# A change to a kernel

A Trainium2 kernel in Tile. Each change is traced through the code before it is run; then its result is given, and at the end why.

## The inputs

From the reference program:

~~~python
D_MODEL = 1024
BATCH = 1
SEQ = 2048
DEPTH = 1
MIX_WIDTH = D_MODEL
ATT_WIDTH = MIX_WIDTH // 2
POOL_WIDTH = MIX_WIDTH - ATT_WIDTH
HEAD_DIM = 64
N_Q_HEADS = ATT_WIDTH // HEAD_DIM
N_KV_HEADS = 2
Q_PER_KV = N_Q_HEADS // N_KV_HEADS
KV_WIDTH = N_KV_HEADS * HEAD_DIM
Q_BLOCK = 128
GRID_W = 64
AXIS_ROPE_DIM = HEAD_DIM // 2
ROPE_THETA = 10000.0
POOL_WINDOWS = (2, 4, 8, 16)
N_POOL_GROUPS = len(POOL_WINDOWS)
POOL_GROUP_DIM = POOL_WIDTH // N_POOL_GROUPS
IN_PROJ_WIDTH = ATT_WIDTH + 2 * KV_WIDTH + POOL_WIDTH
D_FF = 2816
CONV_W = 3
N_MOD = 6
EPS = 1e-6
kernel_name = "hybrid_gqa_pool_convffn_adaln_block"
_drawn_inputs = setup_inputs
def setup_inputs(seed: int = 0) -> dict:
    key = jax.random.key(seed)
    ks = jax.random.split(key, 16)
    f32 = jnp.float32
    nrm = lambda k, shape, s: jax.random.normal(k, shape, f32) * s
    return {
        "x": nrm(ks[0], (BATCH, SEQ, D_MODEL), 1.0),
        "c": nrm(ks[1], (BATCH, D_MODEL), 1.0),
        "w_ada": nrm(ks[2], (DEPTH, D_MODEL, N_MOD * D_MODEL), 0.5 * D_MODEL ** -0.5),
        "b_ada": nrm(ks[3], (DEPTH, N_MOD * D_MODEL), 0.01),
        "norm1_g": 1.0 + nrm(ks[4], (DEPTH, D_MODEL), 0.02),
        "w_in": nrm(ks[5], (DEPTH, D_MODEL, IN_PROJ_WIDTH), D_MODEL ** -0.5),
        "q_norm_g": 1.0 + nrm(ks[6], (DEPTH, HEAD_DIM), 0.02),
        "k_norm_g": 1.0 + nrm(ks[7], (DEPTH, HEAD_DIM), 0.02),
        "w_pool": nrm(ks[8], (DEPTH, N_POOL_GROUPS, POOL_GROUP_DIM, POOL_GROUP_DIM), POOL_GROUP_DIM ** -0.5),
        "pool_scale": 1.0 + nrm(ks[9], (DEPTH, POOL_WIDTH), 0.1),
        "w_out": nrm(ks[10], (DEPTH, MIX_WIDTH, D_MODEL), MIX_WIDTH ** -0.5),
        "norm2_g": 1.0 + nrm(ks[11], (DEPTH, D_MODEL), 0.02),
        "w_up": nrm(ks[12], (DEPTH, D_MODEL, 2 * D_FF), D_MODEL ** -0.5),
        "conv_w": nrm(ks[13], (DEPTH, CONV_W, 2 * D_FF), CONV_W ** -0.5),
        "conv_b": nrm(ks[14], (DEPTH, 2 * D_FF), 0.01),
        "w_down": nrm(ks[15], (DEPTH, D_FF, D_MODEL), D_FF ** -0.5),
    }
def setup_inputs(seed=0):
    import zlib
    import numpy as np
    out = dict(_drawn_inputs(seed))
    spreads = {}
    factors = {'b_ada': 5.252,
     'norm1_g': 8.0,
     'q_norm_g': 8.0,
     'k_norm_g': 8.0,
     'pool_scale': 2.97,
     'norm2_g': 8.0,
     'conv_b': 34.441}
    for name, (base, spread) in spreads.items():
        noise = np.random.default_rng([zlib.crc32(name.encode()), seed]).standard_normal(out[name].shape)
        drawn = base * np.exp(spread * noise) if base else spread * noise
        out[name] = __import__('jax').numpy.asarray(drawn.astype(out[name].dtype))
    for name, factor in factors.items():
        out[name] = (out[name] * factor).astype(out[name].dtype)
    return out
~~~

## The kernel

This version passes the check below. Parts that the changes do not touch are left out, as marked.

~~~python
from contextlib import ExitStack
import numpy as np
import concourse.bass as bass
import concourse.tile as tile
from concourse import mybir
from concourse.masks import make_identity
from concourse._compat import with_exitstack
F32 = mybir.dt.float32
F32R = mybir.dt.float32r
BF16 = mybir.dt.bfloat16
AF = mybir.ActivationFunctionType
ALU = mybir.AluOpType
AX = mybir.AxisListType
PSUM = bass.MemoryType.PSUM
P = 128
T = 2048
D = 1024
KD = D // P
NH = 8
HD = 64
NKV = 2
NG = 4
D_FF = 2816
NF = D_FF // P
EPS = 1e-6
BT = 256
NB = T // BT
QC = 512
NC = T // QC
NKT = T // P
HT = 1024
SL = 342
def step(gen, n=1):
    for _ in range(n):
        try:
            next(gen)
        except StopIteration:
            return False
    return True
class InOrder:
    def __init__(self, tc, eng):
        self.tc, self.eng = tc, eng
    def __getattr__(self, name):
        fn = getattr(self.eng, name)
        return lambda *a, **k: self.tc.keep_in_program_order(fn(*a, **k))
def drain(gen):
    for _ in gen:
        pass
@with_exitstack
def hybrid_block(ctx: ExitStack, tc: tile.TileContext, x, c, w_ada, b_ada, norm1_g, w_in,
# ... lines 51 to 53 left out
    V, S, G, PE, SP = nc.vector, nc.scalar, nc.gpsimd, nc.tensor, nc.sync
# ... lines 55 to 60 left out
    def rows(v):
        return v.rearrange("(a p) -> a p", p=P)
    q_scr = tc.dram_tile([NH, P, T], F32, name="q_scr")
    k_scr = tc.dram_tile([2, NKV, P, T], F32, name="k_scr")
# ... lines 65 to 72 left out
    const = ctx.enter_context(tc.tile_pool(name="const", bufs=1))
    ident = const.tile([P, P], F32, name="ident")
    make_identity(nc, ident)
    identr = const.tile([P, P], F32R, name="identr")
    V.tensor_copy(out=identr, in_=ident)
    ones = const.tile([P, P], F32, name="ones")
    G.memset(ones, 1.0)
    onesz = const.tile([P, 192], F32, name="onesz")
    G.memset(onesz, 0.0)
    G.memset(onesz[:, 64:128], 1.0)
    onesr = const.tile([P, 192], F32R, name="onesr")
    V.tensor_copy(out=onesr, in_=onesz)
    mhalf = const.tile([P, 16], F32, name="mhalf")
    G.memset(mhalf, -0.5)
    cols = const.tile([P, 256], F32, name="cols")
    mod_c = const.tile([P, 4, KD], F32, name="mod_c")
    mx0 = const.tile([P, 4, 4], F32, name="mx0")
    CC, CB, CN1, CN2, CPS, CCB, CW = 0, 8, 56, 64, 72, 76, 128
    def wcol(tap, j):
        n = tap * 44 + j
        return cols[:, CW + n:CW + n + 1] if n < 128 else cols[:, 120 + n - 128:121 + n - 128]
    def rstd_of(pool, ss, n, inv):
        r = pool.tile([P, n], F32, tag=f"rstd{n}", name="rstd", bufs=2)
        G.tensor_scalar(out=r, in0=ss, scalar1=inv, scalar2=EPS, op0=ALU.mult, op1=ALU.add)
        G.tensor_tensor(out=r, in0=r, in1=mhalf[:, 0:n], op=ALU.pow)
        return r
    with tc.tile_pool(name="p1", bufs=1) as p1, \
            tc.tile_pool(name="ps1", bufs=1, space=PSUM) as ps1:
        wi_hi, wi_lo = ([p1.tile([P, KD, n], F32R, name=f"wi_{nm}{n}") for n in (768, 512)]
                        for nm in ("hi", "lo"))
        def wcols(w, c0, n):
            return w[0][:, :, c0:c0 + n] if c0 < 768 else w[1][:, :, c0 - 768:c0 - 768 + n]
        rows_c = p1.tile([P, 2, BT], F32, tag="hf", name="rows_c", bufs=2)[0:8, 0, 0:P]
        SP.dma_start(out=rows_c, in_=rows(c[0]))
        tpc = ps1.tile([P, 512], F32, tag="tp", name="tpcc", bufs=2)
        PE.transpose(out=tpc[:, 0:8], in_=rows_c, identity=ident[0:8, 0:8])
        cact = const.tile([P, KD], F32, name="cact")
        S.activation(out=cact, in_=tpc[:, 0:8], func=AF.Silu)
        rows_a = p1.tile([P, P], F32, tag="rows", name="rows_a", bufs=2)
# ... lines 112 to 119 left out
        rows_b = p1.tile([P, P], F32, tag="rows", name="rows_b", bufs=2)
        SP.dma_start(out=rows_b, in_=cw[0:128])
        tp = ps1.tile([P, 512], F32, tag="tp", name="tpc", bufs=2)
        PE.transpose(out=tp[:, 0:128], in_=rows_a, identity=ident)
        PE.transpose(out=tp[:, 128:256], in_=rows_b, identity=ident)
        V.tensor_copy(out=cols, in_=tp[:, 0:256])
        g10 = p1.tile([P, 10, HD], F32, name="g10")
        qkrow = p1.tile([P, P], F32, tag="rows", name="qkrow", bufs=2)[0:1, :]
        SP.dma_start(out=qkrow[:, 0:64], in_=q_norm_g.unsqueeze(0))
        SP.dma_start(out=qkrow[:, 64:128], in_=k_norm_g.unsqueeze(0))
        gq = ps1.tile([P, 512], F32, tag="tp", name="gq", bufs=2)
# ... lines 131 to 133 left out
        PO = InOrder(tc, PE)
        def big(tag):
            t = p1.tile([P, KD, BT], F32R, tag=tag, name=f"big_{tag}", bufs=2).bitcast(F32)
            t = t.rearrange("p k t -> p (k t)")
            return [t[:, 0:D], t[:, D:2 * D]]
        def small(tag, shape, dtype=F32R, bufs=1):
            t = p1.tile(shape, dtype, tag=tag, name=f"small_{tag}", bufs=bufs)
            if dtype is F32R:
                t = t.bitcast(F32)
            if len(shape) == 3:
                t = t.rearrange("p a b -> p (a b)")
            elif len(shape) == 4:
                t = t.rearrange("p a b c -> p (a b c)")
            return t[:, 0:D]
        BG = V
        def gen_acc(sec, acc, stage, ahead=2, eng=V):
            was = []
            def load(k):
                if k < KD:
                    was.append(stage())
                    SP.dma_start(out=was[k], in_=w_ada[k * P:(k + 1) * P, sec * D:(sec + 1) * D])
# ... lines 155 to 166 left out
        def mod_col(sec, slot, acc):
            ps = ps1.tile([P, 512], F32, tag="pu", name=f"mc{sec}", bufs=2)
            for j in range(KD):
                PE.matmul(ps[:, j:j + 1], acc[:, j * P:(j + 1) * P], ones[:, 0:1], start=True, stop=True)
            tc.keep_in_program_order(
                V.tensor_tensor(out=mod_c[:, slot], in0=ps[:, 0:KD],
                                in1=cols[:, CB + 8 * sec:CB + 8 * sec + 8], op=ALU.add))
        def mod_scale(slot, cn):
            V.scalar_tensor_tensor(out=mod_c[:, slot], in0=mod_c[:, slot], scalar=1.0,
                                   in1=cols[:, cn:cn + 8], op0=ALU.add, op1=ALU.mult)
        def new_acc(sec):
            return p1.tile([P, D], F32, tag="macc", name=f"macc{sec}", bufs=1)
        def stage():
            return p1.tile([P, D], F32, tag="stage", name="stage", bufs=2)
        def gen_col(sec, slot, cn=None):
            acc = new_acc(sec)
            yield from gen_acc(sec, acc, stage, eng=BG)
            for _ in range(4):
                yield
            mod_col(sec, slot, acc)
            if cn is not None:
                mod_scale(slot, cn)
            yield
        def gen_row(sec, slot):
# ... lines 191 to 196 left out
            for n in range(2):
                ps = ps1.tile([P, 512], F32, tag="pu", name=f"mr{sec}_{n}", bufs=2)
# ... lines 199 to 207 left out
            for i, k in enumerate(ks):
# ... lines 209 to 215 left out
                wh = p1.tile([P, D], F32R, tag="woh", name=f"woh{k}", bufs=1)
# ... lines 217 to 222 left out
        def gen_h(b):
            xns = []
            for t in range(2):
                tok = b * BT + t * P
                xt = p1.tile([P, D], F32, tag="xt", name=f"xt{tok}", bufs=3)
                SP.dma_start(out=xt, in_=x[tok:tok + P])
                junk = p1.tile([P, D], BF16, tag="junk", name=f"junk{tok}", bufs=1)
                ss = p1.tile([P, 1], F32, tag="ss", name=f"ss{tok}", bufs=2)
# ... lines 231 to 235 left out
            h_hi = p1.tile([P, KD, BT], F32R, tag="h_hi", name=f"h_hi{b}", bufs=2)
            h_lo = p1.tile([P, KD, BT], F32R, tag="h_lo", name=f"h_lo{b}", bufs=2)
            hts[b] = (h_hi, h_lo)
            for kp in range(KD // 2):
                tp = ps1.tile([P, 2, BT], F32, tag="tp", name=f"tp{b}_{kp}", bufs=2)
                hf = p1.tile([P, 2, BT], F32, tag="hf", name=f"hf{b}_{kp}", bufs=2)
# ... lines 242 to 259 left out
        def stage_a():
            it[0] += 1
            return bufs_a[(it[0] - 1) % len(bufs_a)]
# ... lines 263 to 281 left out
        wp_hi = p1.tile([P, NG, P], F32R, name="wp_hi")
        wp_lo = p1.tile([P, NG, P], F32R, name="wp_lo")
        wps = stage()[:, 0:NG * P].rearrange("p (g d) -> p g d", g=NG)
        SP.dma_start(out=wps, in_=w_pool.rearrange("g c d -> c g d"))
        S.copy(out=wp_hi, in_=wps)
        V.tensor_tensor(out=wp_lo, in0=wps, in1=wp_hi.bitcast(F32), op=ALU.subtract)
        edge = p1.tile([P, NG, 16], F32, name="edge")
# ... lines 289 to 296 left out
        UW = BT + 24
        RB = 0
        prev_u = [None] * NG
        def groups(b):
            return (0, 1, 2, 3) if b < NB - 1 else (3, 2, 1, 0)
        def gen_u(b, us):
            h_hi, h_lo = hts[b]
            last = b == NB - 1
            for g in groups(b):
                u = p1.tile([P, UW], F32, tag=f"u{g}", name=f"u{b}_{g}", bufs=2 + g // 2)
# ... lines 307 to 312 left out
                ps = ps1.tile([P, 512], F32, tag="pu", name=f"pu{b}_{g}", bufs=2)
                n = 0
                w_hi, w_lo = wcols(wi_hi, 768 + g * P, P), wcols(wi_lo, 768 + g * P, P)
                for k in range(KD):
                    for w_, h_ in ((w_hi, h_hi), (w_hi, h_lo), (w_lo, h_hi)):
                        PE.matmul(ps[:, 0:BT], w_[:, k], h_[:, k], start=n == 0, stop=n == 23)
                        n += 1
                        yield
                S.copy(out=u[:, 16:16 + BT], in_=ps[:, 0:BT])
                prev_u[g] = u
                us.append(u)
        def gen_qkv(b, t, chains):
            h_hi, h_lo = hts[b]
            ts_ = slice(t * P, (t + 1) * P)
            tok = b * BT + t * P
            pa = ps1.tile([P, 512], F32, tag="pq", name=f"pa{tok}", bufs=3)
            pb = ps1.tile([P, 512], F32, tag="pq", name=f"pb{tok}", bufs=3)
# ... lines 330 to 336 left out
            raw = p1.tile([P, 10, HD], F32, tag="raw", name=f"raw{tok}", bufs=2)
            rf = raw.rearrange("p h d -> p (h d)")
            S.copy(out=rf[:, 0:384], in_=pa[:, 0:384])
            S.copy(out=rf[:, 384:640], in_=pb[:, 0:256])
            vst = p1.tile([P, NKV, P], F32R, tag="vst", name=f"vst{tok}", bufs=2)
            for a in range(NKV):
                pv = pb[:, 256 + 64 * a:320 + 64 * a]
                vh = vst[:, a, 64 - 64 * a:128 - 64 * a]
                S.copy(out=vh, in_=pv)
                V.tensor_tensor(out=vst[:, a, 64 * a:64 * a + 64], in0=pv, in1=vh.bitcast(F32),
                                op=ALU.subtract)
            SP.dma_start(out=v_scr[tok:tok + P], in_=vst.bitcast(F32))
            cs_t = p1.tile([P, 2, HD], F32, tag="rope", name=f"rope{tok}", bufs=2)
            SP.dma_start(out=cs_t, in_=rope[tok:tok + P])
            chains.append((b, tok, raw, cs_t))
        def gen_rope(b, tok, raw, cs_t, res):
            E = V if b >= RB else G
            t1 = p1.tile([P, 10, HD], F32, tag="t1", name=f"t1{tok}", bufs=1)
            S.activation(out=t1, in_=raw, func=AF.Square)
            V.tensor_tensor(out=raw, in0=raw, in1=g10, op=ALU.mult)
            yield
            ss = p1.tile([P, 10], F32, tag="ss10", name=f"ss10{tok}", bufs=2)
            V.tensor_reduce(out=ss, in_=t1, axis=AX.X, op=ALU.add)
            r = rstd_of(p1, ss, 10, 1.0 / HD)
            yield
            yield
            V.tensor_tensor(out=raw, in0=raw, in1=r.unsqueeze(2).broadcast_to([P, 10, HD]), op=ALU.mult)
            yield
            sn = cs_t[:, 1].rearrange("p (x y i) -> p x y i", x=2, y=2)
            for y in range(2):
                for ax in range(2):
                    o_ = t1.rearrange("p h (x y i) -> p h x y i", x=2, y=2)[:, :, ax, y]
                    i_ = raw.rearrange("p h (x y i) -> p h x y i", x=2, y=2)[:, :, ax, 1 - y]
                    E.tensor_tensor(out=o_, in0=i_, in1=sn[:, ax, y].unsqueeze(1).broadcast_to([P, 10, 16]),
                                    op=ALU.mult)
            E.tensor_tensor(out=raw, in0=raw, in1=cs_t[:, 0].unsqueeze(1).broadcast_to([P, 10, HD]),
                            op=ALU.mult)
            yield
            yield
            V.tensor_tensor(out=raw, in0=raw, in1=t1, op=ALU.add)
            khl = p1.tile([P, NKV, 4, HD], F32R, tag="khl", name=f"khl{tok}", bufs=1)
            for i in range(2):
                S.copy(out=khl[:, :, i], in_=raw[:, 8:10])
            V.tensor_tensor(out=khl[:, :, 2], in0=raw[:, 8:10], in1=khl[:, :, 0].bitcast(F32),
                            op=ALU.subtract)
            S.copy(out=khl[:, :, 3], in_=ones.rearrange("p (a d) -> p a d", a=2))
            yield
            qhl = p1.tile([P, NH, 2, HD], F32R, tag="qhl", name=f"qhl{tok}", bufs=1)
            S.copy(out=qhl[:, :, 0], in_=raw[:, 0:8])
            V.tensor_tensor(out=qhl[:, :, 1], in0=raw[:, 0:8], in1=qhl[:, :, 0].bitcast(F32),
                            op=ALU.subtract)
            res.append((tok, qhl, khl))
            yield
        def gen_tr(tok, qhl, khl):
            for _ in range(4):
                yield
            tr = ps1.tile([P, 4, P], F32R, tag="tr", name=f"trk{tok}", bufs=1)
            for a in range(NKV):
                for i in range(2):
                    PE.transpose(out=tr[:, 2 * i + a],
                                 in_=khl[:, a, 2 * i:2 * i + 2].rearrange("p a d -> p (a d)"),
                                 identity=identr)
                    yield
            kst = p1.tile([P, 2 * NKV, P], F32, tag="kst", name=f"kst{tok}", bufs=1)
            S.copy(out=kst, in_=tr.bitcast(F32))
            SP.dma_start(out=k_scr[:, :, :, tok:tok + P].rearrange("i a p t -> p (i a) t"), in_=kst)
            if tok >= T - BT:
                qst = stage().rearrange("p (h t) -> p h t", t=P)
            else:
                qst = p1.tile([P, NH, P], F32, tag="qst", name=f"qst{tok}", bufs=1)
            for hb in range(2):
                tr = ps1.tile([P, 4, P], F32R, tag="tr", name=f"tr{tok}_{hb}", bufs=1)
                for h in range(4):
                    PE.transpose(out=tr[:, h], in_=qhl[:, hb * 4 + h].rearrange("p a d -> p (a d)"),
                                 identity=identr)
                    yield
                S.copy(out=qst[:, hb * 4:hb * 4 + 4], in_=tr.bitcast(F32))
            SP.dma_start(out=q_scr[:, :, tok:tok + P].rearrange("h p t -> p h t"), in_=qst)
        def windows(b, us, res):
            last = b == NB - 1
            nout = BT + (8 if last else 0)
            L = 16 + BT + (8 if last else 0)
            for i, g in enumerate(groups(b)):
                while len(us) <= i:
                    yield
                u = us[i]
                w = 2 << g
                src, n = u, L
                for lev in range(g + 1):
                    sh = 1 << lev
                    dst = p1.tile([P, UW], F32, tag=f"win{lev % 2}", name=f"win{b}_{g}_{lev}", bufs=1)
# ... lines 428 to 430 left out
                pf = p1.tile([P, 264], F32, tag="pf", name=f"pf{b}_{g}", bufs=1)
# ... lines 432 to 434 left out
                if b == 0:
                    fix.append((8, 0))
                if last:
                    fix.append((256, 8))
                for i0, e0 in fix:
                    V.tensor_tensor(out=pf[:, i0:i0 + 8], in0=src[:, off + i0:off + i0 + 8],
# ... lines 441 to 443 left out
                ph = p1.tile([P, 264], F32R, tag="ph", name=f"ph{b}_{g}", bufs=2)
                pl = p1.tile([P, 264], F32R, tag="pl", name=f"pl{b}_{g}", bufs=2)
                S.copy(out=ph[:, 0:nout], in_=pf[:, 0:nout])
                V.tensor_tensor(out=pl[:, 0:nout], in0=pf[:, 0:nout], in1=ph[:, 0:nout].bitcast(F32),
                                op=ALU.subtract)
                res.append((ph, pl))
                yield
        def gen_mix(b, us):
            nout = BT + (8 if b == NB - 1 else 0)
            t0 = b * BT
            mst = [p1.tile([P, NG, 264], F32R, tag=f"mst{i}", name=f"mst{b}_{i}", bufs=1) for i in range(2)]
            res = []
            wg = windows(b, us, res)
            while not res:
                next(wg)
                yield
            for _ in range(2):
                yield
            for i, g in enumerate(groups(b)):
                while i + 1 < NG and len(res) < i + 2:
                    next(wg)
                    if len(res) < i + 2:
                        yield
                ph, pl = res[i]
                for _ in range(3):
                    yield
                ps = ps1.tile([P, 512], F32, tag="pu", name=f"pm{b}_{g}", bufs=2)
                for n, (w_, h_) in enumerate(((wp_hi, ph), (wp_hi, pl), (wp_lo, ph))):
                    PE.matmul(ps[:, 0:nout], w_[:, g], h_[:, 0:nout], start=n == 0, stop=n == 2)
                    yield
# ... lines 474 to 481 left out
        def chain(*gens):
            for g in gens:
                yield from g
        JP = 3
        def gen_early_max():
            k0 = p1.tile([P, KD, BT], F32R, tag="h_hi", name="k_early", bufs=2).rearrange("p k t -> p (k t)")
            q0 = p1.tile([P, D], F32R, tag="woh", name="q_early", bufs=1)[:, 0:QC]
# ... lines 489 to 494 left out
            for j in range(JP):
                for qt in range(4):
                    ps = ps1.tile([P, 512], F32, tag="tp", name=f"pme{qt}_{j}", bufs=2)
                    PE.matmul(ps, q0[:, qt * P:(qt + 1) * P], k0[:, j * 512:(j + 1) * 512], start=True, stop=True)
                    V.tensor_reduce(out=mx0[:, qt, j:j + 1], in_=ps, axis=AX.X, op=ALU.max)
                    yield
        late = chain(gen_row(2, 0), gen_col(3, 2), gen_col(4, 3, CN2), gen_row(5, 1))
        idle = iter(())
        trs = []
        ropes = []
        mix = idle
        early = gen_early_max()
        SW, EM0, EM1 = 144, 8, 5
        mixed = False
        for b in range(NB):
            us, chains = [], []
            last = b == NB - 1
            nxt = gen_h(b + 1) if not last else idle
            parts = [gen_u(b, us), gen_qkv(b, 0, chains), gen_qkv(b, 1, chains)]
            if last:
# ... lines 515 to 519 left out
            for _ in chain(*parts):
# ... lines 521 to 523 left out
                if chains:
                    ropes.append(gen_rope(*chains.pop(), trs))
                slow = w0 <= n < w0 + (SW if last else 48)
                if n % (4 if slow and last else 4 if slow else 9) == 0 and not step(rope_g) and ropes:
                    rope_g = ropes.pop(0)
                    step(rope_g)
                if n % (2 if slow else 4) == 0 and not step(tr_g) and trs:
                    tr_g = gen_tr(*trs.pop(0))
                    step(tr_g)
                if not last and n >= 64 and n % 3 == 0:
                    step(nxt)
                if n >= 12 and n % (2 if slow else 4) == 1 and not step(mix) and last and us:
                    mix, mixed = gen_mix(b, us), True
                    step(mix)
                if n % 8 == 6:
                    step(late)
                if last and n >= EM0 and n % EM1 == 3:
                    step(early)
            drain(nxt)
            if not mixed:
                drain(mix)
            drain(rope_g)
            while chains:
                ropes.append(gen_rope(*chains.pop(), trs))
            if last:
                while ropes or trs:
                    if trs:
                        drain(gen_tr(*trs.pop(0)))
                    if ropes:
                        drain(ropes.pop(0))
            drain(tr_g)
            mix = gen_mix(b, us) if not mixed else mix
            hts.pop(b)
        drain(late)
        drain(mix)
        drain(early)
    ctx3 = ctx.enter_context(ExitStack())
    with tc.tile_pool(name="po", bufs=1, side="right", reuse_waits="tile") as po, \
            tc.tile_pool(name="ps2", bufs=1, space=PSUM, reuse_waits="tile") as ps2:
        ctx2 = ExitStack()
        ctx4 = ExitStack()
        pw = ctx4.enter_context(tc.tile_pool(name="pw", bufs=1, side="right", reuse_waits="tile"))
        px = ctx2.enter_context(tc.tile_pool(name="px", bufs=1, side="right", reuse_waits="tile"))
        p2 = ctx2.enter_context(tc.tile_pool(name="p2", bufs=1, reuse_waits="tile"))
        kA = p2.tile([P, NKV, T], F32R, name="kA")
        kB = p2.tile([P, NKV, T], F32R, name="kB")
        vt = p2.tile([P, NKT, 5 * HD], F32R, name="vt")
        p2.tile([P, QC], F32, tag="att", name="att_place", bufs=1)
        wo = [[pool.tile([P, 4, D], F32R, name=f"wo{half}_{i}") for i in range(2)]
              for half, pool in ((0, po), (1, pw))]
        ME, QE = SP, SP
        QG, WK = 3, 4
        def ld(late, dst, src):
            if late:
                tc.keep_in_program_order(SP.dma_start(out=dst.bitcast(F32), in_=src))
            else:
                G.dma_start(out=dst.bitcast(F32), in_=src)
        def load_kv(a, parts=((0, T - BT), (T - BT, T))):
            for t0, t1 in parts:
                for i, (m, n) in enumerate(((kA, P), (kB, 65))):
                    ld(a, m[0:n, a, t0:t1], k_scr[i, a, 0:n, t0:t1])
                ld(a, vt[:, t0 // P:t1 // P, 192 * a:192 * a + P],
                   v_scr[t0:t1, a].rearrange("(n p) d -> p n d", p=P))
        def load_wo(half, ks=(0, 4)):
            for k0 in range(*ks, WK):
                for i, m in enumerate(wo[half]):
                    r0 = (half * 4 + k0) * P
                    ld(True, m[:, k0:k0 + WK], wo_scr[i, r0:r0 + WK * P].rearrange("(k p) n -> p k n", p=P))
        V.tensor_copy(out=vt[:, :, 128:192], in_=ones[:, 0:64].unsqueeze(1).broadcast_to([P, NKT, 64]))
        units = [(c_, h) for c_ in range(NC) for h in range(NH)]
        NU = len(units)
        qtiles = {}
        def load_q(u):
            if u >= NU:
                return
            c_, h = units[u]
            qa = p2.tile([P, QC], F32R, tag="qa", name=f"qa{u}", bufs=3)
            qb = p2.tile([P, QC], F32R, tag="qb", name=f"qb{u}", bufs=3)
            cs = slice(c_ * QC, (c_ + 1) * QC)
            (G if u < QG else QE).dma_start(out=qa.bitcast(F32), in_=q_scr[h, :, cs])
            (G if u < QG else QE).dma_start(out=qb[0:64].bitcast(F32), in_=q_scr[h, 0:64, cs])
            qtiles[u] = (qa, qb)
        def gen_max(u):
            c_, h = units[u]
            a = h // 4
            qa, qb = qtiles[u]
            mx = p2.tile([P, 4, 4], F32, tag="mx", name=f"mx{u}", bufs=2) if u else mx0
            for jq in range(0 if u else 4 * JP, 16):
                for j, qt in ((jq // 4, jq % 4) if u == 0 else (jq % 4, jq // 4),):
                    ps = ps2.tile([P, 512], F32, tag="mx", name=f"pmx{u}_{qt}_{j}", bufs=2)
                    PE.matmul(ps, qa[:, qt * P:(qt + 1) * P], kA[:, a, j * 512:(j + 1) * 512],
                              start=True, stop=True)
                    V.tensor_reduce(out=mx[:, qt, j:j + 1], in_=ps, axis=AX.X, op=ALU.max)
                    yield
            nm = p2.tile([P, 4], F32R, tag="nm", name=f"nm{u}", bufs=2)
            V.tensor_reduce(out=nm, in_=mx, axis=AX.X, op=ALU.max, negate=True)
            row = ps2.tile([P, 512], F32, tag="mx", name=f"row{u}", bufs=2)
            yield
            for qt in range(4):
                PE.matmul(row[0:1, qt * P:(qt + 1) * P], nm[:, qt:qt + 1], identr, start=True, stop=True)
            S.copy(out=qb[64:65, :], in_=row[0:1, :])
            yield
        att = {}
        open_units = {}
        ONE_PE = 3
        E1, E2 = V, G
        EA, XY = V, 0
        def gen_unit(u):
            c_, h = units[u]
            a = h // 4
            qa, qb = qtiles.pop(u)
            acc = p2.tile([P, QC], F32, tag="acc", name=f"acc{u}", bufs=1)
            A = ps2.tile([P, 512], F32, tag="A", name=f"A{u}", bufs=1)
            B = ps2.tile([P, 512], F32, tag="B", name=f"B{u}", bufs=1)
            o64 = slice(64 * a, 64 * a + P)
            pend = []
            first = []
            def pv(kt, ph, pl):
                PE.matmul(A, vt[:, kt, 192 * a:192 * a + P], ph, start=kt == 0, stop=kt == NKT - 1)
                PE.matmul(B, vt[:, kt, 64 + 64 * a:192 + 64 * a], pl, start=kt == 0, stop=False)
                if kt >= NKT - ONE_PE:
                    PE.matmul(B, onesr[:, o64], ph, start=False, stop=False)
            for kt in range(NKT):
                ks = slice(kt * P, (kt + 1) * P)
                s = ps2.tile([P, 512], F32, tag="S", name=f"S{u}_{kt}", bufs=3)
                PE.matmul(s, kA[:, a, ks], qa, start=True, stop=False)
                PE.matmul(s, kB[0:65, a, ks], qb[0:65], start=False, stop=True)
                ph = p2.tile([P, QC], F32R, tag="ph", name=f"ph{u}_{kt}", bufs=4)
                pl = p2.tile([P, QC], F32R, tag="pl", name=f"pl{u}_{kt}", bufs=3)
                S.activation(out=ph, in_=s, func=AF.Exp, scale=0.125)
                S.activation(out=s, in_=s, func=AF.Exp, scale=0.125)
                V.tensor_tensor(out=pl, in0=s, in1=ph.bitcast(F32), op=ALU.subtract)
                if kt == 1:
                    G.tensor_tensor(out=acc, in0=first[0].bitcast(F32), in1=ph.bitcast(F32), op=ALU.add)
                elif 1 < kt < NKT - ONE_PE:
                    G.tensor_tensor(out=acc, in0=acc, in1=ph.bitcast(F32), op=ALU.add)
                first.append(ph)
                pend.append((kt, ph, pl))
                if len(pend) > 2:
                    pv(*pend.pop(0))
                yield
            ah = p2.tile([P, QC], F32R, tag="ph", name=f"ah{u}", bufs=4)
            al = p2.tile([P, QC], F32R, tag="pl", name=f"al{u}", bufs=3)
            while pend:
                if len(pend) == 1:
                    S.copy(out=ah, in_=acc)
                    EA.tensor_tensor(out=al, in0=acc, in1=ah.bitcast(F32), op=ALU.subtract)
                pv(*pend.pop(0))
                yield
            for _ in range(XY):
                yield
            PE.matmul(B, onesr[:, o64], ah, start=False, stop=False)
            PE.matmul(B, onesr[:, o64], al, start=False, stop=True)
            dr = slice(64 * a, 64 * a + 64)
            rr = slice(64 - 64 * a, 128 - 64 * a)
            r0 = 64 - 64 * a
            o1 = p2.tile([P, QC], F32, tag="o1", name=f"o1{u}", bufs=1)
            rb = p2.tile([P, QC], F32, tag="rb", name=f"rb{u}", bufs=1)
            rc = p2.tile([P, 4], F32, tag="rc", name=f"rc{u}", bufs=2)
            S.copy(out=o1[dr], in_=A[rr])
            S.copy(out=o1[r0:r0 + 1], in_=B[r0:r0 + 1])
            V.tensor_tensor(out=o1[dr], in0=A[dr], in1=o1[dr], op=ALU.add)
            V.tensor_tensor(out=o1[dr], in0=B[dr], in1=o1[dr], op=ALU.add)
            if u == NU - 1:
                V.reciprocal(out=o1[r0:r0 + 1], in_=o1[r0:r0 + 1])
                open_units[u] = (o1, o1[r0:r0 + 1], dr)
                yield
                return
            SP.dma_start(out=r_scr[u, 0], in_=o1[r0:r0 + 1])
            SP.dma_start(out=rc, in_=r_scr[u, 0].rearrange("o (p i) -> (o p) i", i=4))
            V.reciprocal(out=rc, in_=rc)
            SP.dma_start(out=r_scr[u, 1].rearrange("o (p i) -> (o p) i", i=4), in_=rc)
            SP.dma_start(out=rb[dr], in_=r_scr[u, 1].broadcast_to([64, QC]))
            open_units[u] = (o1, rb, dr)
            yield
        def finish(u):
            c_, h = units[u]
            o1, rb, dr = open_units.pop(u)
            if u == NU - 1:
                row, rb = rb, ps2.tile([P, 512], F32, tag="A", name="rb_last", bufs=1)
                PE.matmul(rb, ones[64 - dr.start:65 - dr.start, :], row, start=True, stop=True)
            if h == 0:
                pool = po if c_ % 2 else px
                att[c_] = pool.tile([P, 4, QC], F32R, tag="atth", name=f"atth{c_}", bufs=1), \
                    pool.tile([P, 4, QC], F32R, tag="attl", name=f"attl{c_}", bufs=1)
            if h % 2 == 0:
                att["f"] = p2.tile([P, QC], F32, tag="att", name=f"att{u}", bufs=1)
# ... lines 711 to 713 left out
            E = V if u == NU - 1 else E1
            E.tensor_tensor(out=at[lo:lo + 64], in0=o1[dr], in1=rb[dr], op=ALU.mult)
            if h % 2 == 1:
                S.copy(out=ah[:, h // 2], in_=at)
                E = V if u == NU - 1 else E2
                E.tensor_tensor(out=al[:, h // 2], in0=at, in1=ah[:, h // 2].bitcast(F32),
                                op=ALU.subtract)
        def load_mix(c_):
            cs = slice(c_ * QC, (c_ + 1) * QC)
            src = []
            for i in range(2):
                m = pw.tile([P, NG, QC], F32R, tag=f"mix{i}", name=f"mix{i}_{c_}", bufs=1)
                ME.dma_start(out=m.bitcast(F32), in_=mix_scr[i, :, :, cs].rearrange("g p t -> p g t"))
                src.append(m)
            return src
        def gen_half(ps, src, half, t, n, start, stop, pinned=False):
            (sh, sl), (wh, wl) = src, wo[half]
            ts_, ns = slice(t * P, (t + 1) * P), slice(n * 512, (n + 1) * 512)
            i = 0
            for k in range(4):
                for l_, r_ in ((sh, wh), (sh, wl), (sl, wh)):
                    mm = PE.matmul(ps, l_[:, k, ts_], r_[:, k, ns], start=start and i == 0, stop=stop and i == 11)
                    if pinned:
                        tc.keep_in_program_order(mm)
                    i += 1
                    yield
        def gen_out(c_, half, wait=0):
# ... lines 741 to 746 left out
            for t in range(4):
                tok = c_ * QC + t * P
                for n in range(2):
                    ns = slice(n * 512, (n + 1) * 512)
                    x1 = px.tile([P, 512], F32, tag="x1", name=f"x1{tok}_{n}_{half}", bufs=2)
                    SP.dma_start(out=x1, in_=x[tok:tok + P, ns] if half == 1 else x1_scr[tok:tok + P, ns])
                    ps = ps2.tile([P, 512], F32, tag="misc", name=f"po{tok}_{n}_{half}", bufs=1)
                    yield from gen_half(ps, src, half, t, n, True, True, (c_, half) == (0, 1) and t < PT)
                    V.tensor_tensor(out=x1, in0=ps, in1=x1, op=ALU.add)
                    SP.dma_start(out=x1_scr[tok:tok + P, ns], in_=x1)
        def gen_ln2(t, x1, junk, hts, bank, stat, wait):
            tok = t * P
            ss = stat.tile([P, 1], F32, tag="ss2", name=f"ss2{tok}", bufs=2)
# ... lines 760 to 766 left out
            for q in range(2):
# ... lines 768 to 772 left out
                hv = hts(q)
                S.copy(out=hv, in_=tp)
                SP.dma_start(out=h2_scr[4 * q:4 * q + 4, :, tok:tok + P].rearrange("k p t -> p k t"),
                             in_=hv.rearrange("p (k t) -> p k t", t=P))
                yield
        def ln2_early(t):
            xt = pw.tile([P, NG, QC], F32R, tag="mix0", name=f"lx{t}", bufs=1)
            ht = pw.tile([P, NG, QC], F32R, tag="mix1", name=f"lh{t}", bufs=1)
            xt = xt.bitcast(F32).rearrange("p g t -> p (g t)")
            ht = ht.bitcast(F32).rearrange("p g t -> p (g t)")
            SP.dma_start(out=xt[:, 0:D], in_=x1_scr[t * P:(t + 1) * P])
            yield from gen_ln2(t, xt[:, 0:D], lambda: xt[:, D:2 * D], lambda q: ht[:, q * 512:(q + 1) * 512],
                               lambda nm: ps2.tile([P, 512], F32, tag="misc", name=nm, bufs=1), p2, LW)
        LW = (4, 4)
        tails = []
        def gen_tail_pool(tags, mix):
            for tag, bufs in tags:
                t, n = divmod(len(tails), 2)
                ps = ps2.tile([P, 512], F32, tag=tag, name=f"pt{t}_{n}", bufs=bufs)
                tails.append(ps)
                yield from gen_half(ps, mix, 1, t, n, True, False)
        mix3 = []
        def gen_first():
            mix3.extend(load_mix(NC - 1))
            for _ in range(12):
                yield
            yield from gen_tail_pool((("misc", 1), ("mx", 2), ("mx", 2)), mix3)
        load_q(0)
        load_kv(0, ((0, T - BT),))
        load_q(1)
# ... lines 803 to 813 left out
        FU, PT = 1, 1
        rate = 0.0
        for u in range(NU):
            nxt = gen_max(u + 1) if u + 1 < NU else iter(())
            if u % NH == 0 and u or u == FU:
                drain(filler)
                c_ = u // NH
# ... lines 821 to 823 left out
            for _ in gen_unit(u):
                n += 1
                step(nxt)
                frac += rate
                while frac >= 1:
                    step(filler)
                    frac -= 1
                if n == 10 and u > 0:
                    finish(u - 1)
                if n == 2:
# ... lines 834 to 843 left out
        drain(filler)
        rest = gen_tail_pool((("S", 3), ("S", 3), ("S", 3), ("B", 1), ("A", 1)), mix3)
        step(rest, 12)
        finish(NU - 1)
        ctx2.close()
        pa = ctx3.enter_context(tc.tile_pool(name="pa", bufs=1, reuse_waits="tile"))
        PARTS = ((0, 640, 322), (640, 768, 386), (1408, 640, 322))
        VS = ((), (), ())
        MU, RE = InOrder(tc, V), (V, V, V)
        OPS = ("b11", "t2", "b21", "t3", "t1", "t4", "b22")
        def raw4(name):
            return pa.tile([P, D], F32, tag="raw4", name=name, bufs=4)
        def raw2(name):
            return pa.tile([P, 512], F32, tag="raw2", name=name, bufs=3)
        def gen_ops(p, res):
# ... lines 859 to 861 left out
            for nm in OPS:
                t[nm] = tuple(pa.tile([P, 4, 386], F32R, tag=f"{nm}{i}", name=f"{nm}{i}_{p}", bufs=1)
                              for i in range(2))
            lo = max(o0 - 1, 0)
            hi = min(o0 - 1 + 2 * N, T)
            c0 = lo - (o0 - 1)
            c1 = hi - (o0 - 1)
            for k in range(4):
                hb = []
                for kh in range(2):
# ... lines 872 to 878 left out
                    if c1 < 2 * N:
                        G.memset(r[:, c1:2 * N], 0.0)
                    hb.append(r)
                    yield
                b11, b12, b21, b22 = hb[0][:, 0:N], hb[0][:, N:2 * N], hb[1][:, 0:N], hb[1][:, N:2 * N]
                def split(nm, src):
                    h_, l_ = t[nm][0][:, k, 0:N], t[nm][1][:, k, 0:N]
                    if p == 0 and nm in ("t1", "t3"):
                        V.tensor_copy(out=h_, in_=src)
                    else:
                        pin(S.copy(out=h_, in_=src))
                    pin(V.tensor_tensor(out=l_, in0=src, in1=h_.bitcast(F32), op=ALU.subtract))
# ... lines 891 to 909 left out
        def gen_w(p, j, res):
# ... lines 911 to 920 left out
            E = V if (p, j) == (0, 0) else G
            def split(nm, src):
                h_ = pv.tile([P, 4, P], F32R, tag="whi", name=f"wh_{nm}{p}_{j}", bufs=7)
                l_ = pv.tile([P, 4, P], F32R, tag="wlo", name=f"wl_{nm}{p}_{j}", bufs=7)
                hf, lf = h_.rearrange("p k f -> p (k f)"), l_.rearrange("p k f -> p (k f)")
                S.copy(out=hf, in_=src)
                eng = V if E is V or nm in VS[p] else G
                eng.tensor_tensor(out=lf, in0=src, in1=hf.bitcast(F32), op=ALU.subtract)
                w[nm] = (h_, l_)
# ... lines 930 to 950 left out
        TW = ((1, 4), (1, 2), (1, 2), (1, 2))
        def gen_tail_att():
            src = att.pop(NC - 1)
            for t in range(4):
                tok = (NC - 1) * QC + t * P
                x1 = pv.tile([P, D], F32, tag=f"y{t}", name=f"x1{tok}", bufs=1)
# ... lines 957 to 966 left out
        def bank(nm):
            if ps3:
                return ps3[0].tile([P, 512], F32, tag="py", name=nm, bufs=3)
            return ps2.tile([P, 512], F32, tag="S", name=nm, bufs=3)
# ... lines 971 to 977 left out
        pv = ctx3.enter_context(tc.tile_pool(name="pv", bufs=1, reuse_waits="tile"))
        wg = gen_w(0, 0, wres)
        n = 0
        for _ in gen_tail_att():
# ... lines 982 to 986 left out
    with tc.tile_pool(name="p3", bufs=1, reuse_waits="tile") as p3, \
            tc.tile_pool(name="ps3", bufs=1, space=PSUM, reuse_waits="tile") as ps3_:
        ps3.append(ps3_)
        gate2 = p3.tile([P, D], F32, tag="y5", name="gate2", bufs=1)
        SP.dma_start(out=gate2, in_=g_scr)
        def gen_wd(p, j, n, tag=""):
            rs, ns = slice(j * P, (j + 1) * P), slice(n * 512, (n + 1) * 512)
            if p == 0:
                src = p3.tile([P, 512], F32, tag="wds", name=f"wds{p}_{j}_{n}", bufs=2)
# ... lines 996 to 1001 left out
            h_ = pool.tile(shape, F32R, tag=tag + "hi" if tag else "wdh", name=f"wdh{p}_{j}_{n}", bufs=7 if tag else 3)
            l_ = pool.tile(shape, F32R, tag=tag + "lo" if tag else "wdl", name=f"wdl{p}_{j}_{n}", bufs=7 if tag else 3)
# ... lines 1004 to 1017 left out
        PROD = (("1", "a11", "b11"), ("6", "s2", "t2"), ("2", "a12", "b21"), ("7", "s3", "t3"),
                ("5", "s1", "t1"), ("4", "a22", "t4"), ("3", "s4", "b22"))
        def gen_up(p, j, kmajor, res):
# ... lines 1021 to 1023 left out
            ug = p3.tile([P, 772], F32, tag="ug", name=f"ug{p}_{j}", bufs=1)
            uv = p3.tile([P, 772], F32, tag="uv", name=f"uv{p}_{j}", bufs=1)
            p1s = p3.tile([P, 386], F32, tag="p1s", name=f"p1s{p}_{j}", bufs=1)[:, 0:N]
            w1 = p3.tile([P, 386], F32, tag="w1", name=f"w1{p}_{j}", bufs=1)[:, 0:N]
            w7 = p3.tile([P, 386], F32, tag="w7", name=f"w7{p}_{j}", bufs=1)[:, 0:N]
            res.append((p, j, ug, uv))
            def bank(i):
                py = kmajor and i < 2
                return ps3_.tile([P, 512], F32, tag="py" if py else "pp", name=f"pp{PROD[i][0]}{p}_{j}",
                                bufs=3 if py else 5)[:, 0:N]
            def prod(ps, i, k):
                (ah, al), (bh, bl) = w[PROD[i][1]], o[PROD[i][2]]
                for m, (l_, r_) in enumerate(((ah, bh), (ah, bl), (al, bh))):
                    mm = PE.matmul(ps, l_[:, k], r_[:, k, 0:N], start=k == 0 and m == 0, stop=k == 3 and m == 2)
                    if kmajor:
                        tc.keep_in_program_order(mm)
                    yield
# ... lines 1041 to 1069 left out
        def gen_gate(p, j, ug, uv):
            o0, no, N = PARTS[p]
            ac = []
            for gv, u in ((0, ug), (1, uv)):
                fj = gv * NF + j
                t_ = p3.tile([P, 768], F32, tag=f"ac{gv}", name=f"ac{gv}{p}_{j}", bufs=1)[:, 0:no]
# ... lines 1076 to 1089 left out
            if (p, j) == seq[-1]:
                gh, gl = (pa.tile([P, 4, 386], F32R, tag=f"b11{i}", name=f"g{i}_last", bufs=1)
                          .rearrange("p a b -> p (a b)")[:, 0:no] for i in range(2))
            else:
                gh = p3.tile([P, 768], F32R, tag="gh", name=f"gh{p}_{j}", bufs=2)[:, 0:no]
                gl = p3.tile([P, 768], F32R, tag="gl", name=f"gl{p}_{j}", bufs=2)[:, 0:no]
# ... lines 1096 to 1100 left out
        def down(p, js, n, t):
            ns = slice(n * 512, (n + 1) * 512)
            ts_ = slice(t * P, (t + 1) * P)
            ps = ps3_.tile([P, 512], F32, tag="py", name=f"py{p}_{js[0]}_{t}_{n}", bufs=3)
# ... lines 1105 to 1114 left out
        def residual(p, i):
            t, n = divmod(i, 2)
            tok = PARTS[p][0] + t * P
            xr = p3.tile([P, 512], F32, tag="wds", name=f"xr{p}_{i}", bufs=2)
            SP.dma_start(out=xr, in_=x1_scr[tok:tok + P, n * 512:(n + 1) * 512])
            return t, n, xr
        def store(p, t, n):
            tok, ns = PARTS[p][0] + t * P, slice(n * 512, (n + 1) * 512)
            SP.dma_start(out=out[tok:tok + P, ns], in_=ys[t][:, ns])
        def gen_down(p, js, n, add=None):
            for t in range(PARTS[p][1] // P):
                down(p, js, n, t)
                if add is not None and add[0:2] == (t, n):
                    yt = ys[t][:, n * 512:(n + 1) * 512]
                    RE[p].tensor_tensor(out=yt, in0=yt, in1=add[2], op=ALU.add)
                if js[-1] == L:
                    store(p, t, n)
                yield
        def chain2(*gens):
            for g in gens:
                yield from g
        gres, wds = {}, {}
        OPEN, NK = 6, 15
        WX = 40
        WS = ((22, 34, 46, 58), (8, 20, 50, 60), (8, 20, 50, 60))
        seq = [(p, j) for p in range(len(PARTS)) for j in range(NF)]
        L = NF - 1
        gate = iter(())
        held = iter(())
        for idx, (p, j) in enumerate(seq):
            nt = PARTS[p][1] // P
            nxt = gen_w(*seq[idx + 1], wres) if idx + 1 < len(seq) else iter(())
            if j == 2:
                while aux:
                    drain(aux.pop(0))
                ys = [(pv if t < 5 else p3).tile([P, D], F32, tag=f"y{t}", name=f"y{p}_{t}", bufs=1)
# ... lines 1151 to 1209 left out
            else:
# ... lines 1211 to 1213 left out
                def part(i, js):
                    t, n = halves[i]
                    if i not in ps_of:
                        tag, bufs = ("pp", 5) if i in (3, 4, 5, 6, 7) else ("py", 3)
                        ps_of[i] = ps3_.tile([P, 512], F32, tag=tag, name=f"pl{t}_{n}", bufs=bufs)
# ... lines 1219 to 1235 left out
_INS = ["x", "c", "w_ada", "b_ada", "norm1_g", "w_in", "q_norm_g", "k_norm_g", "w_pool", "pool_scale",
        "w_out", "norm2_g", "w_up", "conv_w", "conv_b", "w_down"]
def _rope_table():
    f32 = np.float32
    row = np.repeat(np.arange(T // 64), 64).astype(f32)
    col = np.tile(np.arange(64), T // 64).astype(f32)
# ... lines 1242 to 1245 left out
        cs, sn = np.cos(ang).astype(f32), np.sin(ang).astype(f32)
# ... lines 1247 to 1252 left out
def kernel(**inputs):
# ... lines 1254 to 1257 left out
    for name in _INS:
        a = np.ascontiguousarray(inputs[name])
        arrays[f"in_{name}_dram"] = a
        args.append(nc.dram_tensor(f"in_{name}_dram", a.shape, mybir.dt.from_np(a.dtype),
# ... lines 1262 to 1264 left out
    args.append(nc.dram_tensor("in_rope_dram", tab.shape, F32, kind="ExternalInput").ap())
    args.append(nc.dram_tensor("out_0_dram", (1, T, D), F32, kind="ExternalOutput").ap())
# ... lines 1267 to 1271 left out
~~~

## The check

Each version is built for the chip and then run in the instruction-level simulator with its race detector on. The run must end, and the outputs must be finite and agree with the reference within bounds. A version can fail by a data race, a semaphore race, a deadlock, NaN or inf, wrong values, a read of memory that it has not written, or a refusal by the build. The simulator fills memory that was never written with NaN and refuses most reads of bytes that still belong to an earlier tile. Tile gives a tile its slot at its first write; tiles of one tag take their slots in the order in which the code first writes them, while other ready work may be reordered; a deadlock over slots is found when the kernel is built. The race detector takes semaphore waits and drains, with what follows from them, as order. Queue order serves between TensorE's matmuls and transposes, except in the row-tile case below; on another engine it does not order a compute instruction's write after an earlier compute instruction's read, whatever the distance. It also counts as data races, when nothing orders them, two engines on one PSUM bank and 32-partition quadrant, reads included; two matmuls from different row tiles of one tiling mode into one bank and quadrant; and two Pool instructions in which different Q7 cores both read or both write the same 16 partitions, the cores being counted from each operand's start partition. A wait on an engine's compute instruction covers its earlier compute instructions. Most reads of SBUF or PSUM bytes last written under another tensor's name are refused, padding included.

## Change 1, to the kernel above

~~~diff
--- before.py
+++ after.py
@@ -377,9 +377,9 @@
             khl = p1.tile([P, NKV, 4, HD], F32R, tag="khl", name=f"khl{tok}", bufs=1)
             for i in range(2):
                 S.copy(out=khl[:, :, i], in_=raw[:, 8:10])
-            V.tensor_tensor(out=khl[:, :, 2], in0=raw[:, 8:10], in1=khl[:, :, 0].bitcast(F32),
+            V.tensor_tensor(out=khl[:, :, 3], in0=raw[:, 8:10], in1=khl[:, :, 0].bitcast(F32),
                             op=ALU.subtract)
-            S.copy(out=khl[:, :, 3], in_=ones.rearrange("p (a d) -> p a d", a=2))
+            S.copy(out=khl[:, :, 2], in_=onesz[:, 127:191].unsqueeze(1).broadcast_to([P, NKV, HD]))
             yield
             qhl = p1.tile([P, NH, 2, HD], F32R, tag="qhl", name=f"qhl{tok}", bufs=1)
             S.copy(out=qhl[:, :, 0], in_=raw[:, 0:8])
@@ -580,8 +580,8 @@
                 G.dma_start(out=dst.bitcast(F32), in_=src)
         def load_kv(a, parts=((0, T - BT), (T - BT, T))):
             for t0, t1 in parts:
-                for i, (m, n) in enumerate(((kA, P), (kB, 65))):
-                    ld(a, m[0:n, a, t0:t1], k_scr[i, a, 0:n, t0:t1])
+                for i, m in enumerate((kA, kB)):
+                    ld(a, m[:, a, t0:t1], k_scr[i, a, :, t0:t1])
                 ld(a, vt[:, t0 // P:t1 // P, 192 * a:192 * a + P],
                    v_scr[t0:t1, a].rearrange("(n p) d -> p n d", p=P))
         def load_wo(half, ks=(0, 4)):
@@ -592,7 +592,7 @@
         V.tensor_copy(out=vt[:, :, 128:192], in_=ones[:, 0:64].unsqueeze(1).broadcast_to([P, NKT, 64]))
         units = [(c_, h) for c_ in range(NC) for h in range(NH)]
         NU = len(units)
-        qtiles = {}
+        qtiles, maxed = {}, []
         def load_q(u):
             if u >= NU:
                 return
@@ -601,27 +601,47 @@
             qb = p2.tile([P, QC], F32R, tag="qb", name=f"qb{u}", bufs=3)
             cs = slice(c_ * QC, (c_ + 1) * QC)
             (G if u < QG else QE).dma_start(out=qa.bitcast(F32), in_=q_scr[h, :, cs])
-            (G if u < QG else QE).dma_start(out=qb[0:64].bitcast(F32), in_=q_scr[h, 0:64, cs])
+            for r in (0, 64):
+                (G if u < QG else QE).dma_start(out=qb[r:r + 64].bitcast(F32), in_=q_scr[h, 0:64, cs])
             qtiles[u] = (qa, qb)
         def gen_max(u):
             c_, h = units[u]
             a = h // 4
             qa, qb = qtiles[u]
-            mx = p2.tile([P, 4, 4], F32, tag="mx", name=f"mx{u}", bufs=2) if u else mx0
-            for jq in range(0 if u else 4 * JP, 16):
-                for j, qt in ((jq // 4, jq % 4) if u == 0 else (jq % 4, jq // 4),):
-                    ps = ps2.tile([P, 512], F32, tag="mx", name=f"pmx{u}_{qt}_{j}", bufs=2)
-                    PE.matmul(ps, qa[:, qt * P:(qt + 1) * P], kA[:, a, j * 512:(j + 1) * 512],
-                              start=True, stop=True)
-                    V.tensor_reduce(out=mx[:, qt, j:j + 1], in_=ps, axis=AX.X, op=ALU.max)
-                    yield
+            def pair(nm):
+                return ps2.tile([P, 2, 512], F32, tag="mx", name=f"{nm}{u}", bufs=1)
+            if u == 0:
+                mx = mx0
+                for i in range(2):
+                    ps = pair(f"pmx{i}_")
+                    for t in range(2):
+                        qt = 2 * i + t
+                        PE.matmul(ps[:, t], qa[:, qt * P:(qt + 1) * P], kA[:, a, JP * 512:(JP + 1) * 512],
+                                  start=True, stop=True)
+                        V.tensor_reduce(out=mx[:, qt, JP:JP + 1], in_=ps[:, t], axis=AX.X, op=ALU.max)
+                        yield
+            else:
+                mx = p2.tile([P, 4, 2], F32, tag="mx", name=f"mx{u}", bufs=2)
+                for qt in range(4):
+                    qs = slice(qt * P, (qt + 1) * P)
+                    for jj in range(2):
+                        ps = pair(f"pmx{qt}_{jj}_")
+                        for t, q_ in ((0, qa), (1, qb)):
+                            r, j = slice(64 * t, 64 * t + 64), 2 * jj + t
+                            PE.matmul(ps[:, t], q_[r, qs], kA[r, a, j * 512:(j + 1) * 512],
+                                      start=True, stop=True)
+                        yield
+                        V.tensor_reduce(out=mx[:, qt, jj:jj + 1], in_=ps.rearrange("p a n -> p (a n)"),
+                                        axis=AX.X, op=ALU.max)
+                        yield
             nm = p2.tile([P, 4], F32R, tag="nm", name=f"nm{u}", bufs=2)
             V.tensor_reduce(out=nm, in_=mx, axis=AX.X, op=ALU.max, negate=True)
-            row = ps2.tile([P, 512], F32, tag="mx", name=f"row{u}", bufs=2)
+            row = pair("row")[:, 0]
             yield
             for qt in range(4):
                 PE.matmul(row[0:1, qt * P:(qt + 1) * P], nm[:, qt:qt + 1], identr, start=True, stop=True)
-            S.copy(out=qb[64:65, :], in_=row[0:1, :])
+            S.copy(out=qb[0:1, :], in_=row[0:1, :])
+            maxed.append(u)
             yield
         att = {}
         open_units = {}
@@ -647,7 +667,7 @@
                 ks = slice(kt * P, (kt + 1) * P)
                 s = ps2.tile([P, 512], F32, tag="S", name=f"S{u}_{kt}", bufs=3)
                 PE.matmul(s, kA[:, a, ks], qa, start=True, stop=False)
-                PE.matmul(s, kB[0:65, a, ks], qb[0:65], start=False, stop=True)
+                PE.matmul(s, kB[:, a, ks], qb, start=False, stop=True)
                 ph = p2.tile([P, QC], F32R, tag="ph", name=f"ph{u}_{kt}", bufs=4)
                 pl = p2.tile([P, QC], F32R, tag="pl", name=f"pl{u}_{kt}", bufs=3)
                 S.activation(out=ph, in_=s, func=AF.Exp, scale=0.125)
@@ -787,16 +807,24 @@
         tails = []
         def gen_tail_pool(tags, mix):
             for tag, bufs in tags:
+                while tag == "mx" and NU - 1 not in maxed:
+                    yield
                 t, n = divmod(len(tails), 2)
-                ps = ps2.tile([P, 512], F32, tag=tag, name=f"pt{t}_{n}", bufs=bufs)
-                tails.append(ps)
-                yield from gen_half(ps, mix, 1, t, n, True, False)
+                if tag == "mx":
+                    ps = ps2.tile([P, 2, 512], F32, tag=tag, name=f"pt{t}_{n}", bufs=bufs)
+                    two = [ps[:, 0], ps[:, 1]]
+                else:
+                    two = [ps2.tile([P, 512], F32, tag=tag, name=f"pt{t}_{n}", bufs=bufs)]
+                for ps in two:
+                    t, n = divmod(len(tails), 2)
+                    tails.append(ps)
+                    yield from gen_half(ps, mix, 1, t, n, True, False)
         mix3 = []
         def gen_first():
             mix3.extend(load_mix(NC - 1))
             for _ in range(12):
                 yield
-            yield from gen_tail_pool((("misc", 1), ("mx", 2), ("mx", 2)), mix3)
+            yield from gen_tail_pool((("misc", 1), ("mx", 1)), mix3)
         load_q(0)
         load_kv(0, ((0, T - BT),))
         load_q(1)
~~~

### Trace

1. The hunks in order.
 - `khl`: k_lo moves from slot 2 to slot 3. Slot 2 takes `onesz[:, 127:191]` broadcast over NKV.
 - `load_kv`: kB is loaded on 128 rows, not 65.
 - `maxed` list added.
 - `load_q`: qb gets q_scr rows 0:64 twice, at partitions 0 and 64.
 - `gen_max`: tag "mx" of ps2 becomes [P,2,512] with bufs=1. For u>0, K=64 matmuls use qa[0:64] and qb[64:128], with one reduce per pair, and SBUF mx is [P,4,2]. The row copy goes to qb[0:1].
 - `gen_unit`: the second score matmul uses all 128 rows.
 - `gen_tail_pool`: waits on `maxed` and splits one mx tile into two tails. `gen_first` names mx once.

2. Contents of kB. `G.memset(onesz, 0.0)` then `G.memset(onesz[:, 64:128], 1.0)`: column 127 is 1 and columns 128..190 are 0. The slice has 64 columns and ends at 191 of 192. Slot 2 is therefore [1,0,...,0]. `gen_tr` transposes `khl[:, a, 2 * i:2 * i + 2]`; for i=1 rows 0..63 come from slot 2 and rows 64..127 from slot 3. kB is thus row 0 ones, rows 1..63 zeros, rows 64..127 k_lo. kA (i=0) is still k_hi twice.

3. Is the new copy legal? It is ScalarE, SBUF to SBUF, fp32 at byte offset 508, a multiple of 4. The source is [P,2,64] with a zero step in dim 1, and partitions come from dim 0, matching `khl[:, :, 2]`. All four slots of khl are written before the transposes: 0 and 1 by the loop, 2 by this copy, 3 by the subtract. `onesz` is in `const`, filled near the top. Closed.

4. Score arithmetic. qhl slot 0 is q_hi, so q_scr rows 0:64 are q_hi. qb is q_hi in both halves, with row 0 replaced by -max. kB^T qb = 1·(-max) + 0·(q_hi rows 1..63) + k_lo·q_hi. The old form was k_lo·q_hi + 1·(-max). The sums agree, and the zero products come from finite DMA data. If row 0 were replaced before a reader of q_hi in rows 0:64, that reader would be wrong; the max pass reads qb only at 64:128 and qa at 0:64, and the k_lo term uses 64:128. Closed.

5. Was every byte of the wider operands written? kB takes `k_scr[i, a, :, t0:t1]`; `kst` is copied whole from `tr` [P,4,P] and stored on all 128 rows. The parts (0,1792) and (1792,2048) cover T. qb rows 0:64 and 64:128 both come by DMA, then row 0 by `S.copy(out=qb[0:1, :], ...)`, a write after a write that Tile orders through the DMA's completion. No unwritten byte remains.

6. Max values, u>0. First trip qt=0, jj=0: t=0 uses rows 0:64, j=0; t=1 uses rows 64:128, j=1. Then jj=1 gives j=2,3. Last trip qt=3, jj=1: j=2,3. All four 512-key chunks are covered, and mx[:, qt, 0:2] is filled for each of four qt. The reduce over X of [P,4,2] gives nm [P,4]. The estimate drops q_lo·k_hi. Could that break softmax? The subtracted value is constant per query and enters numerator and denominator through the same `s`. Scores are about 64·64 at most in scale before 0.125; a residual of about one F32R rounding shifts the exponent by a small amount and cancels. No overflow.

7. u=0. i=0,1 and t=0,1 give qt=0..3, each writing mx[:, qt, 3] from chunk JP=3. `gen_early_max` writes j=0..2 into mx0 (its load lines are left out, but its loop is printed). Both the old range(12,16) and the new loop give four yields.

8. PSUM space. [P,2,512] fp32 is 4096 bytes, two banks, one buffer; formerly two buffers of one bank. ps2 tags: mx 2, A 1, B 1, S 3, misc 1 = 8 banks. `ps[:, 0]` and `ps[:, 1]` are each exactly one bank.

9. Row tiles. t=0 sits in the row tile at 0 and t=1 in the one at 64, both writing partitions 0..127. The PSUM page of the Trainium skill says that different row tiles may not write one bank and quadrant at once. Does this happen? t=0 goes to bank ps[:,0], t=1 to ps[:,1]. On the next pair each bank meets the same row tile, after a reduce that waited for both. The row tile and the tails use K=128, and their first write follows the preceding reader's release. No bank sees two 64-row tiles unordered. Matmul legality: start partitions 0 and 64 with K=64, lhsT and rhs starting on the same partitions, N=512 into one bank.

10. Does the reduce race with the matmuls? It reads both banks through "p a n -> p (a n)", 1024 contiguous fp32. It overlaps both matmuls, so it depends on both; a wait on the later one covers the earlier. The next pair reuses the slot only after this reduce. For u=0, VectorE reads bank 0 while TensorE may write bank 1: different banks. `tensor_reduce` takes one PSUM input, which is allowed.

11. Deadlock on the single mx slot. In code order each pair's matmuls precede its reduce, and the reduce precedes the next pair's first write. `row = pair("row")[:, 0]` is written after the last reduce and released by the `S.copy` into qb. Can a tail take the slot in between? `while tag == "mx" and NU - 1 not in maxed: yield` stops it until `maxed.append(u)`, which follows that copy. After NU-1 no gen_max remains.

12. Can the guard loop spin for ever in `drain(filler)`? gen_max(u>0) yields 4·2·2+1+1 = 18 times. gen_unit yields 16 + 2 + 1 = 19, with `step(nxt)` on each. maxed holds u+1 by step 18 of unit u, so NU-1 is in by the end of unit NU-2. The drain after the loop is then safe. The place where `gen_first` joins the filler is left out (around 821 to 843); since its first tail holds the only "misc" bank, which `gen_out` needs, the printed uses fit only the last chunk, whose drain is the final one. Old gen_max also had 18 yields, so unit pacing is unchanged.

13. Tails. Order: misc (0,0), mx pair (0,1) and (1,0), three S, B, A = 8 entries, t,n from len(tails) each time. `start` in bank 0 does not clear bank 1, as the zero region is one 2 KiB bank. The consumers in `gen_tail_att` are left out; they receive [P,512] views in the same order. Two tails share a tile name, but as `ps[:, 0]` and `ps[:, 1]`, so a reader of one and a matmul on the other touch different banks.

14. Weighing. SBUF shrinks slightly; no tag grows. The riskiest new access is the pair of 64-row matmuls at row tiles 0 and 64, closed by `PE.matmul(ps[:, t], ...)` giving each row tile its own bank. The second is the single mx slot, closed by the `maxed` guard. What remains open is only in left-out scheduling lines. The forecast is a pass.

Verdict before the run: it passes the check (chance of passing: 86 in 100).

### Result

The version passed the check. It also gave the right result on a Trainium2 chip.

## Why change 1 passed

A near version deadlocked:

~~~text
DeadlockException: Deadlock detected!
Tile pmx3_1_31_12947 (needed by I-12948, InstMatmult from kernel.py::631) is waiting for a slot of tag 'mx' of pool 'ps2' (bufs=1); all of that tag's slots are held by pt0_1_12922.
Tile S31_3_13039 (needed by I-13040, InstMatmult from kernel.py::668) is waiting for a slot of tag 'S' of pool 'ps2' (bufs=3); all of that tag's slots are held by S31_0_13006, S31_1_13015, S31_2_13026.
If the tiles on a line above must be live at the same time, raise bufs= for their tag or give some of them another tag.
  line 1292, in kernel: with tile.TileContext(nc) as tc:
~~~

From that version to this one:

~~~diff
--- before.py
+++ after.py
@@ -593,5 +593,5 @@
         units = [(c_, h) for c_ in range(NC) for h in range(NH)]
         NU = len(units)
-        qtiles = {}
+        qtiles, maxed = {}, []
         def load_q(u):
             if u >= NU:
@@ -642,4 +642,5 @@
                 PE.matmul(row[0:1, qt * P:(qt + 1) * P], nm[:, qt:qt + 1], identr, start=True, stop=True)
             S.copy(out=qb[0:1, :], in_=row[0:1, :])
+            maxed.append(u)
             yield
         att = {}
@@ -753,5 +754,5 @@
                 for l_, r_ in ((sh, wh), (sh, wl), (sl, wh)):
                     mm = PE.matmul(ps, l_[:, k, ts_], r_[:, k, ns], start=start and i == 0, stop=stop and i == 11)
-                    if pinned is True or pinned == "first" and i == 0:
+                    if pinned:
                         tc.keep_in_program_order(mm)
                     i += 1
@@ -807,4 +808,6 @@
         def gen_tail_pool(tags, mix):
             for tag, bufs in tags:
+                while tag == "mx" and NU - 1 not in maxed:
+                    yield
                 t, n = divmod(len(tails), 2)
                 if tag == "mx":
@@ -816,5 +819,5 @@
                     t, n = divmod(len(tails), 2)
                     tails.append(ps)
-                    yield from gen_half(ps, mix, 1, t, n, True, False, "first" if tag == "mx" else False)
+                    yield from gen_half(ps, mix, 1, t, n, True, False)
         mix3 = []
         def gen_first():
~~~

The riskiest place is tag "mx" of `ps2`, cut to one two-bank buffer used by both `gen_max` and the tails of `gen_first`. A tail's sum is left open (`True, False`) for a second half that is added in left-out lines, so its tile keeps the slot, and a tail writing first before the last `gen_max` finishes starves it.

The near version had no guard. There `pt0_1` held the only "mx" slot while `pmx3_1_31`, the last pair (qt=3, jj=1) of `gen_max(31)`, waited. The S line likely follows: `S31_0` to `S31_2` need `qb`, whose row 0 is written after that max.

This version has `while tag == "mx" and NU - 1 not in maxed: yield`, and `maxed.append(u)` stands after the `S.copy` that ends the row tile's use. Tiles of one tag are first written in code order, so every max tile and the row precede the tail. That rule is in the check; the single slot is in the code and the message. The near version's pin on the first tail matmul also went; the guard without that removal was not run.

Before the change the tag had two one-bank buffers, so one early tail likely left `gen_max` a slot; the pacing lines are left out. The 64-row matmuls pass because each row tile has its own bank.

The trace in hindsight. The forecast was right. Step 11 decided it: it asked whether a tail could take the slot in between and closed that with the guard. Step 12 recounts correctly: `gen_max` yields 4·2·2+1+1 = 18 times and `gen_unit` 16+2+1 = 19, so unit 30 puts 31 into `maxed`.

Step 12 guessed from left-out lines where `gen_first` joins the filler; the near version's message agrees that a tail was reached before `gen_max(31)` had ended. Step 13 rested on the left-out readers in `gen_tail_att`. The pass settles both for this build, and the chip run also gave the right result with the 64-row pairs and the reduced max estimate.

To carry over. When a tag is cut to one buffer that a short-lived loop shares with a tile held to the end, check that the long-lived tile's first write is coded after the loop's last use, here by a guard set after the final row copy.
